# A change to a kernel

A Trainium2 kernel in raw Bass. Each change is traced through the code before it is run; then its result is given, and at the end why.

## The inputs

From the reference program:

~~~python
D_MODEL = 1024
BATCH = 1
SEQ = 2048
DEPTH = 1
DEC_BATCH = 8
DEC_SEQ = 1
PAST_LEN = 8192
PAGE_SIZE = 128
HEAD_DIM = 128
MIX_WIDTH = D_MODEL
GDN_HEADS = (MIX_WIDTH // 2) // HEAD_DIM
GDN_DK = HEAD_DIM
GDN_DV = HEAD_DIM
GDN_CONV = 4
GDN_CHUNK = 64
GDN_QK = GDN_HEADS * GDN_DK
GDN_V = GDN_HEADS * GDN_DV
GDN_CONV_CH = 2 * GDN_QK + GDN_V
DSA_HEADS = (MIX_WIDTH - GDN_V) // HEAD_DIM
DSA_KV_HEADS = 2
DSA_GROUP = DSA_HEADS // DSA_KV_HEADS
DSA_Q = DSA_HEADS * HEAD_DIM
DSA_KV = DSA_KV_HEADS * HEAD_DIM
IDX_HEADS = 8
IDX_DIM = 64
INDEX_W_SCALE = (IDX_HEADS * IDX_DIM) ** -0.5
TOPK_MAX = 256
Q_BLOCK = 128
NUM_BUCKETS = 32
MAX_DISTANCE = 128
D_FF = 2816
FFN_CONV = 3
EPS = 1e-6
_SPLIT_SIZES = (GDN_CONV_CH, GDN_V, GDN_HEADS, GDN_HEADS, DSA_Q, DSA_KV, DSA_KV, IDX_HEADS * IDX_DIM, IDX_DIM, IDX_HEADS)
D_IN = sum(_SPLIT_SIZES)
SPLIT_POINTS = tuple(int(p) for p in np.cumsum(_SPLIT_SIZES)[:-1])
kernel_name = 'hybrid_gdn_dsa_convffn_step'
~~~

The reference program's inputs, by name, type and shape:

~~~text
x_prompt: float32 [1, 2048, 1024]
x_sample: float32 [8, 1, 1024]
cache_k: float32 [1, 640, 128, 2, 128]
cache_v: float32 [1, 640, 128, 2, 128]
cache_idx_k: float32 [1, 640, 128, 64]
state_gdn: float32 [1, 8, 4, 128, 128]
state_gdn_conv: float32 [1, 8, 3, 1536]
state_ffn_conv: float32 [1, 8, 2, 5632]
page_table: int32 [8, 64]
rel_bias: float32 [32, 4]
norm_mix: float32 [1, 1024]
w_in: float32 [1, 1024, 3664]
gdn_conv_w: float32 [1, 4, 1536]
gdn_a_log: float32 [1, 4]
gdn_dt_bias: float32 [1, 4]
gdn_out_norm: float32 [1, 128]
q_norm: float32 [1, 128]
k_norm: float32 [1, 128]
w_out: float32 [1, 1024, 1024]
norm_ffn: float32 [1, 1024]
w_up: float32 [1, 1024, 5632]
ffn_conv_w: float32 [1, 3, 5632]
ffn_conv_b: float32 [1, 5632]
w_down: float32 [1, 2816, 1024]
~~~

## The kernel

This version passes the check below. Parts that the changes do not touch are left out, as marked.

~~~python
from contextlib import ExitStack, contextmanager
import math
import numpy as np
import concourse.bass as bass
from concourse import mybir
F32 = mybir.dt.float32
F32R = mybir.dt.float32r
BF16 = mybir.dt.bfloat16
I32 = mybir.dt.int32
U32 = mybir.dt.uint32
ALU = mybir.AluOpType
ACT = mybir.ActivationFunctionType
AX = mybir.AxisListType
ds = bass.ds
P = 128
SEQ, DEC, D = 2048, 8, 1024
KD = D // P
NT = SEQ // P
TILES = NT + 1
COLS = TILES * P
TOK = SEQ + DEC
HD = 128
GH = 4
QH, KVH = 4, 2
# ... lines 25 to 38 left out
FF = 2816
NF = FF // P
CONVW = CONV_CH // P
# ... lines 42 to 51 left out
BUCKETS = 32
def bucket_starts():
    n = np.arange(1, 256)
    half = BUCKETS // 2
# ... lines 56 to 61 left out
        self.eng, self.sem, self.n, self.base, self.per = eng, sem, 0, 0, None
# ... lines 63 to 75 left out
class Ctx:
    def __init__(self, nc, stack, name):
        self.nc, self.stack, self.name, self.all = nc, stack, name, []
    def sb(self, name, shape, dt=F32):
        return self.stack.enter_context(self.nc.sbuf_tensor(f"{self.name}_{name}", shape, dt))
    def ps(self, name, shape, dt=F32):
        return self.stack.enter_context(self.nc.psum_tensor(f"{self.name}_p_{name}", shape, dt))
    def sem(self, name):
        s = self.stack.enter_context(self.nc.semaphore(f"{self.name}_{name}"))
        self.all.append(s)
        return s
    def sems(self, name, n=2):
        return [self.sem(f"{name}{i}") for i in range(n)]
# ... lines 89 to 106 left out
        block = open_block(nc, stack, c)
        @block.gpsimd
        def _(pool):
            pool.memset(K.ident[:, :], 0.0).then_inc(s_base, 1)
            pool.memset(K.ones[:, :], 1.0).then_inc(s_base, 1)
            pool.memset(K.below[:, :], BIG).then_inc(s_base, 1)
            pool.wait_ge(s_base, 4 + 3)
            pool.affine_select(out=K.ident[:, :], in_=K.ident[:, :], compare_op=ALU.not_equal, fill=1.0,
                               base=0, pattern=[[-1, P]], channel_multiplier=1)
            pool.affine_select(out=K.upto[:, :], in_=K.ones[:, :], compare_op=ALU.is_ge, fill=0.0,
                               base=0, pattern=[[1, P]], channel_multiplier=-1)
            pool.affine_select(out=K.before[:, :], in_=K.ones[:, :], compare_op=ALU.is_gt, fill=0.0,
                               base=0, pattern=[[1, P]], channel_multiplier=-1)
            pool.affine_select(out=K.after[:, :], in_=K.ones[:, :], compare_op=ALU.is_gt, fill=0.0,
                               base=0, pattern=[[-1, P]], channel_multiplier=1)
            pool.affine_select(out=K.below[:, :], in_=K.below[:, :], compare_op=ALU.is_ge, fill=-BIG,
                               base=384, pattern=[[-1, 896]], channel_multiplier=1).then_inc(s_rel, 1)
            pool.drain()
        @block.sync
        def _(sp):
            credit(sp, c)
            sp.dma_start(K.rb[:, :, :], rel_bias.rearrange("(o b) h -> o b h", o=1).broadcast_to([P, BUCKETS, QH]))\
              .then_inc(s_load, 16)
            sp.wait_ge(s_load, 4 + 16)
# ... lines 131 to 136 left out
        last = dve.tensor_scalar(K.near[:, h, :], ge, diff[:, 0, h:h + 1], None, ALU.mult)
# ... lines 138 to 145 left out
def project(nc, K, x_prompt, x_sample, norm_mix, w_in):
    RING = 4
    with phase(nc, "proj") as (c, stack):
        x = [c.sb(f"x{b}", [P, D]) for b in range(RING)]
        junk = c.sb("junk", [P, D])
        stat = c.sb("stat", [P, 4, TILES])
        gain = c.sb("gain", [P, KD])
# ... lines 153 to 155 left out
        p_t = [c.ps(f"t{b}", [P, KD, P]) for b in range(2)]
        p_kv = [c.ps(f"kv{b}", [P, 512]) for b in range(2)]
        p_sm = [c.ps(f"sm{b}", [P, 512]) for b in range(2)]
        s_w, s_gain, s_sum, s_mean, s_root, s_inv, s_norm, s_turn, s_ht, s_mm, s_out, s_span, s_step = (
# ... lines 160 to 162 left out
        block = open_block(nc, stack, c)
# ... lines 164 to 166 left out
        def _(sp):
            for t in range(TILES):
                if t == 1:
                    sp.dma_start(gain[:, :], norm_mix.rearrange("(k p) -> p k", p=P), allow_slow_non_contiguous=True).then_inc(s_gain, 16)
                if t >= RING:
                    sp.wait_ge(s_turn, t - RING + 1)
                if t < NT:
                    sp.dma_start(x[t % RING][:, :], x_prompt[t * P:(t + 1) * P, :]).then_inc(s_load[t % RING], 16)
                else:
                    sp.dma_start(x[t % RING][0:DEC, :], x_sample).then_inc(s_load[t % RING], 16)
        @block.gpsimd
        def _(pool):
            pool.iota(span[:, :], pattern=[[-1, 256]], base=P, channel_multiplier=1, allow_small_or_imprecise_dtypes=True).then_inc(s_span, 1)
        @block.scalar
        def _(act):
            act.dma_start(w_kv[:, :, :], rows[:, :, C_K:C_IQ]).then_inc(s_w, 16)
            act.dma_start(w_small[:, :, 0:2 * GH], rows[:, :, C_AB:C_Q]).then_inc(s_w, 16)
            act.dma_start(w_small[:, :, 2 * GH:], rows[:, :, C_IK:D_IN]).then_inc(s_w, 16)
            for i in range(TILES + 4):
                t = stage(i)
                if t is not None:
                    act.wait_ge(s_load[t % RING], t // RING * 16 + 16)
                    if t:
                        act.wait_ge(s_sum, t)
                    act.activation(junk[:, :], x[t % RING][:, :], ACT.Square, accum_out=stat[:, 0, t:t + 1]).then_inc(s_sum, 1)
                t = stage(i - 1)
                if t is not None:
                    act.wait_ge(s_mean, t + 1)
                    act.activation(stat[:, 2, t:t + 1], stat[:, 1, t:t + 1], ACT.Sqrt).then_inc(s_root, 1)
                t = stage(i - 4)
                if t is not None:
                    act.wait_ge(s_mm, t + 1)
                    act.activation(K.k[:, t, :], p_kv[t % 2][:, 0:KVH * HD], ACT.Copy)
                    act.activation(K.v[:, t, :], p_kv[t % 2][:, KVH * HD:], ACT.Copy)
                    act.activation(K.small[:, t, :], p_sm[t % 2][:, 0:SMALL], ACT.Copy).then_inc(s_out, 1)
# ... lines 202 to 249 left out
def keys(nc, K, k_norm, outs):
    with phase(nc, "keys") as (c, stack):
        sq = c.sb("sq", [P, TILES * KVH, HD])
        stat = c.sb("stat", [P, 4, TILES * KVH])
        gain = c.sb("gain", [P, HD])
        st = [c.sb(f"st{b}", [P, 3, P]) for b in range(2)]
        p_t = [c.ps(f"t{b}", [P, 4, P]) for b in range(2)]
        s_w, s_step, s_mean, s_root, s_normed, s_store, s_high = (c.sem(n) for n in
                                                                  ("w", "step", "mean", "root", "normed", "store", "high"))
        s_st, s_turn, s_out = c.sem("st"), c.sem("turn"), c.sem("out")
        kk = K.k[:, :, :].rearrange("p t (g d) -> p (t g) d", g=KVH)
        block = open_block(nc, stack, c)
        @block.sync
        def _(sp):
            sp.dma_start(gain[:, :], k_norm.rearrange("(o d) -> o d", o=1).broadcast_to([P, HD])).then_inc(s_w, 16)
            small = K.small[:, :, 2 * GH:2 * GH + ID]
            sp.dma_start(K.d_v, K.v[:, 0:NT, :]).then_inc(s_store, 16)
            sp.dma_start(outs["p_idx"].rearrange("(t p) c -> p t c", p=P), small[:, 0:NT, :]).then_inc(s_store, 16)
            sp.dma_start(outs["s_idx"], K.small[0:DEC, NT, 2 * GH:2 * GH + ID]).then_inc(s_store, 16)
            sp.dma_start(outs["p_v"].rearrange("(t p) c -> p t c", p=P), K.v[:, 0:NT, :]).then_inc(s_store, 16)
            sp.dma_start(outs["s_v"], K.v[0:DEC, NT, :]).then_inc(s_store, 16)
            sp.wait_ge(s_normed, 1)
            sp.dma_start(outs["p_k"].rearrange("(t p) c -> p t c", p=P), K.k[:, 0:NT, :]).then_inc(s_store, 16)
            sp.dma_start(outs["s_k"], K.k[0:DEC, NT, :]).then_inc(s_store, 16)
            for q in range(4):
                sp.wait_ge(s_out, q * 4 + 4)
                sp.dma_start(K.d_kt[:, :, q * 512:(q + 1) * 512], K.kt[:, :, q * 512:(q + 1) * 512]).then_inc(s_store, 16)
            sp.wait_ge(s_store, 176)
# ... lines 278 to 303 left out
        def _(act):
            act.wait_ge(s_mean, 1)
            act.activation(stat[:, 2, :], stat[:, 1, :], ACT.Sqrt).then_inc(s_root, 1)
        @block.gpsimd
        def _(pool):
            pool.wait_ge(s_normed, 1)
            for t in range(TILES):
                if t >= 2:
                    pool.wait_ge(s_turn, t - 1)
                pool.tensor_copy(st[t % 2][:, 0:KVH, :], K.k[:, t, :].rearrange("p (g d) -> p g d", g=KVH))
                for half in range(2):
                    last = pool.tensor_copy(st[t % 2][:, KVH, half * ID:(half + 1) * ID], K.small[:, t, 2 * GH:2 * GH + ID])
                last.then_inc(s_st, 1)
        @block.tensor
        def _(pe):
            for t in range(TILES):
                pe.wait_ge(s_st, t + 1)
                if t >= 2:
                    pe.wait_ge(s_out, t - 1)
                for g in range(3):
                    last = pe.transpose(p_t[t % 2][:, g, :], st[t % 2][:, g, :], K.ident[:, :])
                last.then_inc(s_turn, 1)
def channels(nc, K, w_in, conv_w, conv_state, outs):
    WIDTH, BANKS = 412, 3
    ORDER = (4, 0, 1, 2, 3)
    NG = len(ORDER)
    cols_of = lambda idx: slice(ORDER[idx] * WIDTH, min((ORDER[idx] + 1) * WIDTH, TOK))
    IQS = IH // 2
    PLAIN = CONVW // 3
    PER = 3 + 2
# ... lines 334 to 344 left out
    with phase(nc, "chan") as (c, stack):
# ... lines 346 to 351 left out
        taps = c.sb("taps", [P, 4, CONVW])
# ... lines 353 to 355 left out
        s_taps, s_zero, s_step, s_state, s_past = (c.sem(n) for n in ("taps", "zero", "step", "state", "past"))
        s_held, s_iqst = c.sems("held"), c.sems("iqst", IQS)
        s_mm, s_high, s_lo, s_evac, s_hist, s_conv, s_silu = (c.sem(n) for n in ("mm", "high", "lo", "evac", "hist", "conv", "silu"))
        s_old, s_kept, s_tail = (c.sem(n) for n in ("old", "kept", "tail"))
        s_w, s_st = c.sems("w"), c.sems("st")
# ... lines 361 to 364 left out
        block = open_block(nc, stack, c)
# ... lines 366 to 368 left out
        def _(sp):
# ... lines 370 to 383 left out
            for u in range(FROM):
                g, m = divmod(u, IQS)
                cols, at = plain(g), m * WIDTH
                keep = min(cols.stop, SEQ) - cols.start
# ... lines 388 to 459 left out
        def _(act):
# ... lines 461 to 478 left out
            for u in range(FROM):
                g, m = divmod(u, IQS)
                cols, at = plain(g), m * WIDTH
                keep = min(cols.stop, SEQ) - cols.start
# ... lines 483 to 507 left out
        def _(dve):
# ... lines 509 to 526 left out
            for u in range(FROM):
                g, m = divmod(u, IQS)
                cols, at = plain(g), m * WIDTH
                keep = min(cols.stop, SEQ) - cols.start
# ... lines 531 to 540 left out
            for n in range(IQS, CHUNKS):
                for idx in range(NG):
# ... lines 543 to 546 left out
                    side.until(share(n * NG + idx, KD))
            side.rest()
LEVELS = 7
class Events(dict):
    def __init__(self, c):
        super().__init__()
        self.c = c
    def __missing__(self, name):
        self[name] = self.c.sem(name)
        return self[name]
PAIRS = DEC // 2
SIDE = 16
QUARTERS = 4
# ... lines 560 to 583 stand in the diff
                sp.dma_start(m[b][:, :, 0:n], K.d_mix[:, :, rows].rearrange("k p n -> p k n")).then_inc(s_m[b], 16)
                sp.wait_ge(s_norm[b], 4 + j)
                sp.wait_ge(s_st[b], 4 + j * 16)
                sp.dma_start(x[b][0:n, :], x_prompt[rows, :] if n == P else x_sample).then_inc(s_x[b], 16)
            def store(j, b, n=P):
                rows = ds(j * 256 + b * P, P) if n == P else slice(SEQ, TOK)
                sp.wait_ge(s_x2[b], 4 + j + 1)
                sp.dma_start(K.d_x2[rows, :], x[b][0:n, :]).then_inc(s_st[b], 16)
            load(0, 0)
            load(0, 1)
            with sp.Fori(0, LAST - 1) as j:
                for b in range(2):
                    store(j, b)
                    load(j + 1, b)
            store(LAST - 1, 0)
            load(LAST, 0, DEC)
            store(LAST - 1, 1)
            store(LAST, 0, DEC)
            sp.wait_ge(s_st[0], 4 + (LAST + 1) * 16)
# ... lines 603 to 624 stand in the diff
                multiply(j + 1, 0)
                turn(j, 1)
# ... lines 627 to 661 stand in the diff
                dve.tensor_tensor(x[b][:, :], p_y[b][:, :, :].rearrange("p a n -> p (a n)"), x[b][:, :], ALU.add)\
                   .then_inc(s_x2[b], 1)
                dve.wait_ge(s_sum[b], 4 + j + 1)
                dve.tensor_scalar(stat[b][:, 1:2], stat[b][:, 0:1], 1.0 / D, EPS, ALU.mult, ALU.add).then_inc(s_mean[b], 1)
# ... lines 666 to 685 stand in the diff
    ORDER = (4, 0, 1, 2, 3)
    cols_of = lambda g: slice(g * WIDTH, min((g + 1) * WIDTH, TOK))
    with phase(nc, "up") as (c, stack):
        two = lambda name, shape, dt=F32: [c.sb(f"{name}{b}", shape, dt) for b in range(2)]
        w = two("w", [P, KD, P])
        wh, wl = two("wh", [P, KD, P], F32R), two("wl", [P, KD, P], F32R)
        pre = two("pre", [P, 2 + TOK])
        acc = two("acc", [P, TOK])
        past = two("past", [P, 2, P])
        rows = c.sb("rows", [42, FF])
        slab = c.sb("slab", [P, 4, P])
        taps = c.sb("taps", [P, 4, 2, NF])
# ... lines 698 to 704 stand in the diff
        old = conv_state.rearrange("r (s m) -> r s m", s=2)
        block = open_block(nc, stack, c)
        @block.sync
        def _(sp):
            credit(sp, c)
            sp.sem_inc(S["free"], 4)
            def load(n, b):
                for s in range(2):
                    sp.wait_ge(s_wl[s], 4 + n)
                    sp.dma_start(w[s][:, :, :], wv[:, :, ds(n * P + s * FF, P)]).then_inc(s_w[s], 16)
                sp.wait_ge(S["hist"], 4 + n * 2 - 2)
                sp.dma_start(past[b][0:PAST, :, :], old[:, :, ds(n * P, P)]).then_inc(s_past[b], 16)
            def store(n):
                sp.wait_ge(S["res"], 4 + n + 1)
                sp.dma_start(K.d_act[ds(n, 1), :, :].rearrange("o p n -> (o p) n"), acc[1][:, :]).then_inc(s_st, 16)
            sp.wait_ge(S["zero"], 4 + 4)
            for s in range(2):
                sp.dma_start(w[s][:, :, :], wv[:, :, s * FF:s * FF + P]).then_inc(s_w[s], 16)
# ... lines 723 to 733 left out
            for s in range(2):
# ... lines 735 to 737 left out
                sp.dma_start(outs["s_fconv"][:, 1, cols], rows[o + 2:o + 2 + DEC, :]).then_inc(S["state"], 16)
            sp.dma_start(outs["s_fconv"][:, 0, :], conv_state.rearrange("(b j) n -> b j n", j=2)[:, 1, :])\
              .then_inc(S["state"], 16)
            sp.wait_ge(S["state"], 4 + 80)
            sp.wait_ge(s_st, 4 + NF * 16)
        @block.tensor
        def _(pe):
            pe.wait_ge(S["slab"], 4 + 64)
            for i in range(4):
                last = pe.transpose(p_taps[:, i, :], slab[:, i, :], K.ident[:, :])
            last.then_inc(S["tturn"], 1)
            def side(j, b, s):
                n = j * 2 + b
                pe.wait_ge(s_past[b], 4 + j * 16 + 16)
                pe.wait_ge(s_conv[s], 4 + n)
                pe.wait_ge(S["free"], 8 + n * 10 + s * 5 + 1)
                pe.transpose(p_x[s][:, 0, :], past[b][:, s, :], K.ident[:, :])
# ... lines 755 to 761 stand in the diff
                        pe.wait_ge(s_wl[s], 4 + n + 1)
# ... lines 763 to 768 stand in the diff
                                    last = pe.matmul(p_g[u][:, 0:cols.stop - cols.start], wp[s][:, k, :], hp[:, k, cols],
                                                     start=(k == 0 and m == 0), stop=(k == KD - 1 and m == 2))
# ... lines 771 to 776 stand in the diff
                act.wait_ge(s_w[s], 4 + n * 16 + 16)
                act.wait_ge(S["mm"], 4 + (n - 1) * 10 + s * 5 + 5)
                act.activation(wh[s][:, :, :], w[s][:, :, :], ACT.Copy).then_inc(s_wh[s], 1)
            def take(n, s, u):
                cols = cols_of(ORDER[u])
                act.wait_ge(S["mm"], 4 + n * 10 + s * 5 + u + 1)
                act.activation(pre[s][:, 2 + cols.start:2 + cols.stop], p_g[u][:, 0:cols.stop - cols.start], ACT.Copy)\
                   .then_inc(S["free"], 1)
            def copies(n, last):
                for s in range(2):
                    act.wait_ge(s_conv[s], 4 + n)
                    act.wait_ge(S["hist"], 4 + n * 2 + s - 1)
                    for u in range(5):
                        take(n, s, u)
                        if s == 1 and u == 2:
                            act.wait_ge(s_conv[0], 4 + n + 1)
# ... lines 793 to 801 stand in the diff
            copies(NF - 1, True)
        @block.gpsimd
        def _(pool):
            with pool.Fori(0, NF) as n:
                for s in range(2):
                    pool.wait_ge(s_wh[s], 4 + n + 1)
# ... lines 808 to 818 stand in the diff
            step = Steps(dve, S["step"])
            with dve.Fori(0, NF) as n:
                step.enter(n, 4, NF)
                for s in range(2):
                    tap = [taps[:, i, s, ds(n, 1)] for i in range(4)]
                    a, t, lead = acc[s][:, 0:SEQ], acc[s][:, SEQ:], s * 32
                    dve.wait_ge(S["free"], 8 + n * 10 + s * 5 + 5)
                    dve.wait_ge(S["hist"], 4 + n * 2 + s + 1)
                    if s == 0:
                        dve.wait_ge(S["res"], 4 + n)
                    else:
                        dve.wait_ge(s_st, 4 + n * 16)
# ... lines 831 to 841 left out
                dve.tensor_tensor(acc[1][:, :], acc[0][:, :], acc[1][:, :], ALU.mult).then_inc(S["res"], 1)
                step.leave()
def ffn_down(nc, K, w_down, outs):
    with phase(nc, "down") as (c, stack):
        H = D // 2
        CH = NF // 2
        TG = 4
        WIDE = TG * P
        NGRP = NT // TG
        PER = NT + 1
        RING, BANKS = 3, 8
        LAST = 2 * NGRP * CH
# ... lines 854 to 856 left out
        wh, wl = c.sb("wh", [P, NF, H], F32R), c.sb("wl", [P, NF, H], F32R)
# ... lines 858 to 860 left out
        p_y = [c.ps(f"y{b}", [P, H]) for b in range(BANKS)]
        s_w, s_next = c.sems("w", RING), c.sems("next", CH)
        s_a = c.sems("a", RING)
        s_x, s_st = c.sems("x", BANKS), c.sems("st", BANKS)
        s_wh, s_wl, s_ah, s_al, s_mm, s_y, s_sa, s_sah, s_sal = (
            c.sem(n) for n in ("wh", "wl", "ah", "al", "mm", "y", "sa", "sah", "sal"))
        block = open_block(nc, stack, c)
        step_of = lambda o, g, k: (o * NGRP + g) * CH + k
        def tiles(o, g):
            first = o * PER + (0 if g == 0 else 1 + g * TG)
# ... lines 871 to 874 left out
        cols_of = lambda i: slice(i // PER * H, (i // PER + 1) * H)
# ... lines 876 to 908 left out
        def _(act):
# ... lines 910 to 923 left out
            def high(t):
                act.wait_ge(s_a[t % RING], (t // RING + 1) * 16)
                if t >= RING:
                    act.wait_ge(s_mm, t - RING + 1)
                act.activation(ah[t % RING][:, :, :], a[t % RING][:, :, :], ACT.Copy).then_inc(s_ah, 1)
# ... lines 929 to 947 left out
        def _(pool):
            for t in range(LAST):
                pool.wait_ge(s_ah, t + 1)
                if t >= RING:
                    pool.wait_ge(s_mm, t - RING + 1)
                pool.tensor_tensor(al[t % RING][:, :, :], a[t % RING][:, :, :], ah[t % RING][:, :, :].bitcast(F32), ALU.subtract)\
                    .then_inc(s_al, 1)
                if t == 0:
                    pool.wait_ge(s_sah, 1)
                    pool.tensor_tensor(sal[:, :, :], sa[:, :, :], sah[:, :, :].bitcast(F32), ALU.subtract).then_inc(s_sal, 1)
# ... lines 958 to 984 left out
        def _(dve):
            def low(o, k):
                dve.wait_ge(s_wh, o * CH + k + 1)
                src = w_next[:, 2 * k:2 * k + 2, :] if o else w[k % RING][:, :, :]
                dve.tensor_tensor(wl[:, 2 * k:2 * k + 2, :], src, wh[:, 2 * k:2 * k + 2, :].bitcast(F32), ALU.subtract).then_inc(s_wl, 1)
            def add(o, g):
                dve.wait_ge(s_mm, step_of(o, g, CH - 1) + 1)
                for i in tiles(o, g):
                    n = rows_of(i)[1]
                    dve.wait_ge(s_x[i % BANKS], (i // BANKS + 1) * 16)
                    dve.tensor_tensor(x[i % BANKS][0:n, :], p_y[i % BANKS][0:n, :], x[i % BANKS][0:n, :], ALU.add).then_inc(s_y, 1)
            for k in range(CH):
                low(0, k)
            for g in range(NGRP - 1):
                add(0, g)
            for k in range(CH - 3):
                low(1, k)
            add(0, NGRP - 1)
            for k in range(CH - 3, CH):
                low(1, k)
            for g in range(NGRP):
                add(1, g)
PAIRED = NT // 2
class Select:
    RING = 3
    def __init__(self, c, K, pairs, stored, count):
        self.c, self.K, self.pairs, self.stored, self.count_for = c, K, list(pairs), stored, count
        two = lambda name, shape, dt=F32: [c.sb(f"{name}{b}", shape, dt) for b in range(2)]
# ... lines 1013 to 1023 left out
        self.S = {n: c.sem(f"sel_{n}") for n in "score relu sum own tried signs step left".split()}
# ... lines 1025 to 1029 left out
    def first(self, t):
        return sum(len(self.units(u)) for _, _, u in self.tiles() if u < t)
    def nth(self, t):
        return t - 2 * self.pairs[0]
    cols = staticmethod(lambda t, kc: slice(kc * 512, min(kc * 512 + 512, (t + 1) * P)))
# ... lines 1035 to 1045 left out
        for half in range(2):
# ... lines 1047 to 1049 left out
        S = self.S
# ... lines 1051 to 1068 left out
        S = self.S
# ... lines 1070 to 1086 left out
        S = self.S
# ... lines 1088 to 1106 left out
    def vector(self, dve):
        K, S = self.K, self.S
        trial, other, miss, count, signs = self.trial, self.other, self.miss, self.count, self.signs
        step = Chain(dve, S["step"])
        step(dve.tensor_scalar(self.iw[:, :, :], K.small[:, :, 2 * GH + ID:], INDEX_SCALE, None, ALU.mult))
        for p in self.pairs:
# ... lines 1113 to 1124 left out
                        dve.tensor_scalar(s[:, cols], r, w, None, ALU.mult).then_inc(S["sum"], 1)
# ... lines 1126 to 1138 left out
            for m in range(32):
                dve.wait_ge(S["tried"], q * 33 + m + 1)
                bit = 31 - m
                last = dve.tensor_scalar(self.tie[:, 0:na], self.sc[0][:, 0:na], trial[:, 0:1].bitcast(F32), None, ALU.is_ge, ALU.add,
                                         accum_out=count[:, 0:1])
# ... lines 1144 to 1186 left out
    def __init__(self, stream, total, first=1.0):
        self.stream, self.total, self.at, self.first, self.spent = stream, total, 0.0, first, 0.0
# ... lines 1189 to 1198 left out
        for _ in self.stream:
            pass
class Attention:
    RING, LAG, DEEP = 3, 2, 3
    W_S, W_T, W_E = 1.2, 1.2, 1.6
    def __init__(self, c, K, tiles):
        self.c, self.K, self.tiles = c, K, tiles
        self.NS = len(tiles) * QH
        most = (max(tiles) + 1) * P
        two = lambda name, shape, dt=F32: [c.sb(f"a_{name}{b}", shape, dt) for b in range(2)]
# ... lines 1209 to 1215 left out
        self.gain = c.sb("a_gain", [P, 1])
        self.sq = c.sb("a_sq", [P, QH, P])
        self.rq = c.sb("a_rq", [P, self.NS])
        self.bias, self.sums, self.inv = (c.sb(f"a_{n}", [P, self.NS]) for n in ("bias", "sums", "inv"))
        self.p_l = [c.ps(f"a_l{i}", [P, 512]) for i in range(2)]
        self.p_t, self.p_o = c.ps("a_t", [P, 4, P]), c.ps("a_o", [P, 512])
        self.S = {n: c.sem(f"a_{n}") for n in ("gain sq mean root scale consts qg lg evac max exp turn copied pv took step").split()}
        self.s_q, self.s_left, self.s_st = c.sems("a_q"), c.sems("a_left"), c.sems("a_st")
# ... lines 1224 to 1239 left out
        return sum(self.groups(m) for m in range(n))
# ... lines 1241 to 1247 left out
        K, S = self.K, self.S
# ... lines 1249 to 1286 left out
        K, S = self.K, self.S
# ... lines 1288 to 1361 left out
        K, S = self.K, self.S
# ... lines 1363 to 1417 left out
        part = self.rq[:, t * QH:(t + 1) * QH]
# ... lines 1419 to 1421 left out
        part = self.rq[:, t * QH:(t + 1) * QH]
        dve.wait_ge(self.S["copied"], i + 1)
        dve.tensor_scalar(part, part, EPS, None, ALU.add).then_inc(self.S["mean"], 1)
    def scale(self, dve, step, t):
        part = self.rq[:, t * QH:(t + 1) * QH]
        dve.wait_ge(self.S["root"], t + 1)
        step(dve.reciprocal(part, part))
        dve.tensor_scalar(part, part, SCALE, None, ALU.mult).then_inc(self.S["scale"], 1)
    def vector(self, dve):
        K, S = self.K, self.S
        step = Chain(dve, S["step"])
# ... lines 1433 to 1464 left out
        S = self.S
# ... lines 1466 to 1482 left out
class Delta:
# ... lines 1484 to 1488 left out
        self.c, self.K, self.out_gain, self.state_out = c, K, out_gain, state_out
        two = lambda name, shape: [c.sb(f"{name}{b}", shape) for b in range(2)]
# ... lines 1491 to 1496 left out
        self.st = c.sb("st", [P, 2, 24])
        self.gain = c.sb("gain", [P, 1])
        self.A, self.B = ([c.ps(f"{n}{b}", HW) for b in range(2)] for n in "AB")
        self.S = {n: c.sem(n) for n in ("gain zero gb sq ss sums root row er dif dec eup qd turnk kn kwd turnv vb back kh gram sys syst at "
                                        "first blank mask yv ycopy prod upd wt wtc vnew vnc kv kvo state osq mean oroot on outt res step").split()}
        self.s_raw, self.s_z, self.s_st = c.sems("ld"), c.sems("ldz"), c.sems("st")
# ... lines 1503 to 1512 left out
    low = staticmethod(lambda t: t[:, :, :].rearrange("p h n -> p (h n)")[:, 0:256])
    high = staticmethod(lambda t: t[:, :, :].rearrange("p h n -> p (h n)")[:, 256:512])
# ... lines 1515 to 1523 left out
        S, N = self.S, self.N
# ... lines 1525 to 1553 left out
    def tensor(self, pe, side, pairs):
        K, S, A, B = self.K, self.S, self.A, self.B
# ... lines 1556 to 1673 left out
        S, A, B, st = self.S, self.A, self.B, self.st
# ... lines 1675 to 1734 left out
        K, S = self.K, self.S
# ... lines 1736 to 1782 left out
        K, S, A, B, st = self.K, self.S, self.A, self.B, self.st
        step = Chain(dve, S["step"], self.steps)
# ... lines 1785 to 1837 left out
                dve.tensor_tensor(self.xt[b][:, :, :], self.wide(K.ident[:, :]), self.xt[b][:, :, :], ALU.subtract).then_inc(S["first"], 1)
# ... lines 1839 to 1867 left out
            dve.tensor_tensor(st[:, :, 16:20], st[:, :, 16:20], st[:, :, 0:4], ALU.add).then_inc(S["mean"], 1)
# ... lines 1869 to 1885 left out
        self.c, self.K, self.a_log, self.dt_bias = c, K, a_log, dt_bias
# ... lines 1887 to 1890 left out
        self.S = {n: c.sem(f"g_{n}") for n in "load step abs exp one ln g cum cum_exp iota sig alog diff freed ready".split()}
# ... lines 1892 to 1899 left out
        K, S, flat, x, pos, e, bias = self.K, self.S, self.flat, self.x, self.pos, self.e, self.bias
        step = Chain(dve, S["step"])
# ... lines 1902 to 1927 left out
        K = self.K
# ... lines 1929 to 1935 left out
        K, S, flat = self.K, self.S, self.flat
# ... lines 1937 to 1948 left out
        K, S, flat = self.K, self.S, self.flat
# ... lines 1950 to 1954 left out
    def __init__(self, eng, sem, n=0):
        self.eng, self.sem, self.n = eng, sem, n
# ... lines 1957 to 1960 left out
class Sample:
    R = GH * DEC
    UNITS, PER = PAIRS * PAGE // 8, PAGE // 8
# ... lines 1964 to 1971 left out
        self.c, self.K, self.ins, self.outs = c, K, ins, outs
# ... lines 1973 to 1987 left out
        self.q, self.qsq, self.inv = (c.sb(n, [P, QH, DEC]) for n in "q qsq inv".split())
# ... lines 1989 to 2000 left out
        self.S = {n: c.sem(f"s_{n}") for n in (
            "pid iq wd bd w wread turn copy score mul sum "
            "load state diag gates sq ss inv eg rs columns read vnew osq turned apart upd usum oss oinv ors mixed stored "
            "row total iota cut spread taken before left right box boxes spreadmm slots "
            "q asq ass ainv aroot newp newl lnread aturn acopy used maxed mturn mdiag mxb sub exp sums pv tot out outst step").split()}
# ... lines 2006 to 2008 left out
        self.part = [c.sb(f"part{b}", [P, 8, 2 * IH]) for b in range(2)]
# ... lines 2010 to 2012 left out
        self.st, self.vm = c.sb("st", [P, R, HD]), c.sb("vm", [R, R, HD])
# ... lines 2014 to 2318 left out
    def rule_vector(self, dve, step):
# ... lines 2320 to 2363 left out
        for i in range(R // 4):
            yield self.W_RULE
            dve.wait_ge(S["upd"], i + 1)
            part = st[:, i * 4:(i + 1) * 4, :].rearrange("p a v -> p (a v)")
# ... lines 2368 to 2437 left out
    def slot_tensor(self, pe):
# ... lines 2439 to 2444 left out
        for u in range(self.BOXES):
            i, half = divmod(u, 2)
# ... lines 2447 to 2614 left out
    def attend_vector(self, dve, step):
        K, S, bank, NC = self.K, self.S, self.bank, self.NC
        q, inv, ln, lg, mx, tot, share, bias, diff = self.q, self.inv, self.ln, self.lg, self.mx, self.tot, self.share, self.bias, self.diff
# ... lines 2618 to 2662 left out
        half = [lg[:, :, u, :, :].rearrange("p q i h -> p q (i h)") for u in range(2)]
# ... lines 2664 to 2710 left out
            def _(sp):
                gate.sync(sp)
                alongside(att.sync(sp, {-1: (0, 1), 6: (2,), 20: (3,)}), beside(sample.sync(sp)))
                att.finished(sp)
                sample.finished(sp)
            @block.tensor
            def _(pe):
                gate.tensor(pe)
                alongside(att.tensor(pe), beside(sample.tensor(pe)))
            @block.scalar
            def _(act):
                gate.scalar(act)
                alongside(att.scalar(act), beside(sample.scalar(act)))
            @block.gpsimd
            def _(pool):
                gate.gpsimd(pool)
                sample.begin(pool)
                alongside(att.gpsimd(pool), beside(sample.gpsimd(pool)))
            @block.vector
            def _(dve):
                gate.vector(dve)
                dve.wait_ge(gate.S["ready"], 1)
                alongside(att.vector(dve), beside(sample.vector(dve)))
# ... lines 2734 to 2740 left out
            def _(sp):
                rule.sync(sp, beside2(att2.sync(sp, {})), pairs)
                att2.finished(sp)
            @block.tensor
            def _(pe):
                rule.tensor(pe, beside2(att2.tensor(pe)), pairs)
            @block.scalar
            def _(act):
                rule.scalar(act, beside2(att2.scalar(act)), pairs)
            @block.gpsimd
            def _(pool):
                rule.gpsimd(pool, beside2(att2.gpsimd(pool)), pairs)
            @block.vector
            def _(dve):
                rule.vector(dve, beside2(att2.vector(dve)), pairs)
# ... lines 2756 to 2759 left out
def build(nc, ins, outs):
# ... lines 2761 to 2772 left out
    with ExitStack() as held:
        def keep(name, shape, dt=F32, stack=held):
            return stack.enter_context(nc.sbuf_tensor(name, shape, dt))
# ... lines 2776 to 2778 left out
        with ExitStack() as mixer:
# ... lines 2780 to 2799 left out
            with ExitStack() as rule:
                per_token = lambda name: keep(name, [P, TILES, GH], F32, rule)
                K.g, K.beta, K.decay_sum = per_token("g"), per_token("beta"), per_token("gc")
                K.kdec, K.bexp, K.glast = per_token("kdec"), per_token("bexp"), per_token("glast")
                K.join, K.join_t = keep("join", [P, LEVELS, P], F32, rule), keep("join_t", [P, LEVELS, P], F32, rule)
                K.state = keep("state", [P, GH, HD], F32, rule)
                K.q_gain = ins["q_norm"].rearrange("l (p o) -> (l p) o", o=1)
                K.taken, K.new_taken = keep("taken", [P, PAIRS, PAGE], F32, rule), keep("new_taken", [P, PAIRS], F32, rule)
                K.half, K.halves = keep("half", [P, 2], F32, rule), keep("halves", [P, P], F32, rule)
                K.page_before = keep("page_before", [P, P], F32, rule)
                K.row, K.dist = keep("row", [P, QUARTERS, PAIRS], I32, rule), keep("dist", [P, QUARTERS, PAIRS], F32, rule)
# ... lines 2811 to 2819 stand in the diff
class Held:
    pass
_OUTS = [("y_prompt", (1, SEQ, D)), ("y_sample", (DEC, 1, D)),
         ("p_k", (1, 1, SEQ, KVH, HD)), ("p_v", (1, 1, SEQ, KVH, HD)), ("p_idx", (1, 1, SEQ, ID)),
         ("p_gdn", (1, 1, GH, HD, HD)), ("p_gconv", (1, 1, 3, CONV_CH)), ("p_fconv", (1, 1, 2, 2 * FF)),
         ("s_k", (1, DEC, 1, KVH, HD)), ("s_v", (1, DEC, 1, KVH, HD)), ("s_idx", (1, DEC, 1, ID)),
         ("s_gdn", (1, DEC, GH, HD, HD)), ("s_gconv", (1, DEC, 3, CONV_CH)), ("s_fconv", (1, DEC, 2, 2 * FF))]
# ... lines 2827 to 2831 left out
_INS = ["x_prompt", "x_sample", "cache_k", "cache_v", "cache_idx_k", "state_gdn", "state_gdn_conv",
        "state_ffn_conv", "page_table", "rel_bias", "norm_mix", "w_in", "gdn_conv_w", "gdn_a_log", "gdn_dt_bias",
        "gdn_out_norm", "q_norm", "k_norm", "w_out", "norm_ffn", "w_up", "ffn_conv_w", "ffn_conv_b", "w_down"]
# ... lines 2835 to 2848 left out
~~~

## The check

Each version is built for the chip and then run in the instruction-level simulator with its race detector on. The run must end, and the outputs must be finite and agree with the reference within bounds. A version can fail by a data race, a semaphore race, a deadlock, NaN or inf, wrong values, a read of memory that it has not written, or a refusal by the build. The simulator fills memory that was never written with NaN and refuses most reads of bytes that still belong to an earlier tile.

## Change 1, to the kernel above

~~~diff
--- before.py
+++ after.py
@@ -560,24 +560,29 @@
 def mix(nc, K, x_prompt, x_sample, w_out, norm_ffn):
     with phase(nc, "mix") as (c, stack):
         two = lambda name, shape, dt=F32: [c.sb(f"{name}{b}", shape, dt) for b in range(2)]
-        w = c.sb("w", [P, KD, D])
-        m, x, xn = two("m", [P, KD, P]), two("x", [P, D]), two("xn", [P, D])
-        junk, h = c.sb("junk", [P, D], BF16), c.sb("h", [P, KD, P])
+        with ExitStack() as landing:
+            lands = Ctx(nc, landing, "mix")
+            w = lands.sb("w", [P, KD, D])
+            m = [lands.sb(f"m{b}", [P, KD, P]) for b in range(2)]
+        wl, ml = c.sb("wl", [P, KD, D], F32R), two("ml", [P, KD, P], F32R)
+        wh, mh, x = c.sb("wh", [P, KD, D], F32R), two("mh", [P, KD, P], F32R), two("x", [P, D])
+        xn = c.sb("xn", [P, D])
         stat = two("stat", [P, 4])
         gain = c.sb("gain", [P, KD])
         p_y = [c.ps(f"y{b}", [P, 2, 512]) for b in range(2)]
         p_t = [c.ps(f"t{b}", [P, KD, P]) for b in range(2)]
-        s_w = c.sem("w")
-        s_m, s_x, s_mm, s_x2, s_sum, s_mean, s_root, s_inv, s_norm, s_turn, s_ht, s_st = (
-            c.sems(n) for n in "m x mm x2 sum mean root inv norm turn ht st".split())
-        s_high, s_low = c.sem("high"), c.sem("low")
+        s_w = c.sems("w", KD)
+        s_gain, s_wh, s_wl = c.sem("gain"), c.sem("wh"), c.sem("wl")
+        s_m, s_mh, s_ml, s_x, s_mm, s_x2, s_sum, s_mean, s_root, s_inv, s_norm, s_ht, s_st = (
+            c.sems(n) for n in "m mh ml x mm two sum mean root inv norm ht st".split())
+        s_turn = c.sem("turn")
         block = open_block(nc, stack, c)
         LAST = NT // 2
         @block.sync
         def _(sp):
             credit(sp, c)
             sp.dma_start(gain[:, :], norm_ffn.rearrange("(k p) -> p k", p=P), allow_slow_non_contiguous=True)\
-              .then_inc(s_w, 16)
+              .then_inc(s_gain, 16)
             def load(j, b, n=P):
                 rows = ds(j * 256 + b * P, P) if n == P else slice(SEQ, TOK)
                 sp.wait_ge(s_mm[b], 4 + j)
@@ -603,22 +608,24 @@
             sp.wait_ge(s_st[1], 4 + LAST * 16)
         @block.tensor
         def _(pe):
-            def multiply(j, b):
-                pe.wait_ge(s_m[b], 4 + j * 16 + 16)
+            def multiply(j, b, first=False):
+                pe.wait_ge(s_ml[b], 4 + j + 1)
                 pe.wait_ge(s_x2[b], 4 + j)
                 for k in range(KD):
-                    for half in range(2):
-                        last = pe.matmul(p_y[b][:, half, :], m[b][:, k, :], w[:, k, half * 512:(half + 1) * 512],
-                                         start=(k == 0), stop=(k == KD - 1))
+                    if first:
+                        pe.wait_ge(s_wl, 4 + k + 1)
+                    for i, (mp, wp) in enumerate(((mh, wh), (mh, wl), (ml, wh))):
+                        for half in range(2):
+                            last = pe.matmul(p_y[b][:, half, :], mp[b][:, k, :], wp[:, k, half * 512:(half + 1) * 512],
+                                             start=(k == 0 and i == 0), stop=(k == KD - 1 and i == 2))
                 last.then_inc(s_mm[b], 1)
             def turn(j, b):
                 pe.wait_ge(s_norm[b], 4 + j + 1)
                 pe.wait_ge(s_ht[b], 4 + j)
                 for k in range(KD):
-                    last = pe.transpose(p_t[b][:, k, :], xn[b][:, k * P:(k + 1) * P], K.ident[:, :])
-                last.then_inc(s_turn[b], 1)
-            pe.wait_ge(s_w, 4 + 32)
-            multiply(0, 0)
+                    last = pe.transpose(p_t[b][:, k, :], xn[:, k * P:(k + 1) * P], K.ident[:, :])
+                last.then_inc(s_turn, 1)
+            multiply(0, 0, True)
             with pe.Fori(0, LAST) as j:
                 multiply(j, 1)
                 turn(j, 0)
@@ -627,35 +634,36 @@
             turn(LAST, 0)
         @block.scalar
         def _(act):
-            act.dma_start(w[:, :, :], w_out.rearrange("(k p) n -> p k n", p=P)).then_inc(s_w, 16)
+            for k in range(KD):
+                act.dma_start(w[:, k, :], w_out[k * P:(k + 1) * P, :]).then_inc(s_w[k], 16)
+            def split(j, b):
+                act.wait_ge(s_m[b], 4 + j * 16 + 16)
+                act.activation(mh[b][:, :, :], m[b][:, :, :], ACT.Copy).then_inc(s_mh[b], 1)
             def stats(j, b):
                 act.wait_ge(s_x2[b], 4 + j + 1)
-                act.activation(junk[:, :], x[b][:, :], ACT.Square, accum_out=stat[b][:, 0:1]).then_inc(s_sum[b], 1)
+                act.wait_ge(s_turn, 4 + j * 2 + b)
+                act.activation(xn[:, :], x[b][:, :], ACT.Square, accum_out=stat[b][:, 0:1]).then_inc(s_sum[b], 1)
                 act.wait_ge(s_mean[b], 4 + j + 1)
                 act.activation(stat[b][:, 2:3], stat[b][:, 1:2], ACT.Sqrt).then_inc(s_root[b], 1)
-            def high(j, b, n=P):
-                act.wait_ge(s_ht[b], 4 + j + 1)
-                act.activation(K.ht[:, :, ds(j * 256 + b * P, n)], h[:, :, 0:n], ACT.Copy).then_inc(s_high, 1)
+            split(0, 0)
+            for k in range(KD):
+                act.wait_ge(s_w[k], 4 + 16)
+                act.activation(wh[:, k, :], w[:, k, :], ACT.Copy).then_inc(s_wh, 1)
+            split(0, 1)
             stats(0, 0)
-            with act.Fori(0, LAST) as j:
+            with act.Fori(0, LAST - 1) as j:
+                split(j + 1, 0)
                 stats(j, 1)
-                high(j, 0)
+                split(j + 1, 1)
                 stats(j + 1, 0)
-                high(j, 1)
-            high(LAST, 0, DEC)
-        @block.gpsimd
-        def _(pool):
-            def low(j, b, n=P):
-                cols = ds(j * 256 + b * P, n)
-                pool.wait_ge(s_high, 4 + j * 2 + b + 1)
-                pool.tensor_tensor(K.hl[:, :, cols], h[:, :, 0:n], K.ht[:, :, cols].bitcast(F32), ALU.subtract).then_inc(s_low, 1)
-            with pool.Fori(0, LAST) as j:
-                low(j, 0)
-                low(j, 1)
-            low(LAST, 0, DEC)
+            split(LAST, 0)
+            stats(LAST - 1, 1)
+            stats(LAST, 0)
         @block.vector
         def _(dve):
-            dve.wait_ge(s_w, 4 + 32)
+            def lower(j, b):
+                dve.wait_ge(s_mh[b], 4 + j + 1)
+                dve.tensor_tensor(ml[b][:, :, :], m[b][:, :, :], mh[b][:, :, :].bitcast(F32), ALU.subtract).then_inc(s_ml[b], 1)
             def norm(j, b):
                 dve.wait_ge(s_x[b], 4 + j * 16 + 16)
                 dve.wait_ge(s_mm[b], 4 + j + 1)
@@ -666,20 +674,31 @@
                 dve.wait_ge(s_root[b], 4 + j + 1)
                 dve.reciprocal(stat[b][:, 3:4], stat[b][:, 2:3]).then_inc(s_inv[b], 1)
                 dve.wait_ge(s_inv[b], 4 + j + 1)
-                dve.wait_ge(s_turn[b], 4 + j)
-                dve.tensor_scalar(xn[b][:, :], x[b][:, :], stat[b][:, 3:4], None, ALU.mult).then_inc(s_norm[b], 1)
-            def scale(j, b):
-                dve.wait_ge(s_turn[b], 4 + j + 1)
-                dve.wait_ge(s_low, 4 + j * 2 + b)
-                dve.tensor_tensor(h[:, :, :], p_t[b][:, :, :],
-                                  gain[:, :].unsqueeze(2).broadcast_to([P, KD, P]), ALU.mult).then_inc(s_ht[b], 1)
+                dve.tensor_scalar(xn[:, :], x[b][:, :], stat[b][:, 3:4], None, ALU.mult).then_inc(s_norm[b], 1)
+            def scale(j, b, n=P):
+                dve.wait_ge(s_turn, 4 + j * 2 + b + 1)
+                dve.tensor_tensor(K.h_full[:, :, ds(j * 256 + b * P, n)], p_t[b][:, :, 0:n],
+                                  gain[:, :].unsqueeze(2).broadcast_to([P, KD, n]), ALU.mult).then_inc(s_ht[b], 1)
+            lower(0, 0)
+            for k in range(KD):
+                dve.wait_ge(s_wh, 4 + k + 1)
+                dve.tensor_tensor(wl[:, k, :], w[:, k, :], wh[:, k, :].bitcast(F32), ALU.subtract).then_inc(s_wl, 1)
+            lower(0, 1)
+            dve.wait_ge(s_gain, 4 + 16)
             norm(0, 0)
-            with dve.Fori(0, LAST) as j:
+            with dve.Fori(0, LAST - 1) as j:
+                lower(j + 1, 0)
                 norm(j, 1)
                 scale(j, 0)
+                lower(j + 1, 1)
                 norm(j + 1, 0)
                 scale(j, 1)
-            scale(LAST, 0)
+            lower(LAST, 0)
+            norm(LAST - 1, 1)
+            scale(LAST - 1, 0)
+            norm(LAST, 0)
+            scale(LAST - 1, 1)
+            scale(LAST, 0, DEC)
 def ffn_up(nc, K, w_up, conv_w, conv_b, conv_state, outs):
     PAST = DEC * 2
     WIDTH = 412
@@ -698,7 +717,7 @@
         p_g = [c.ps(f"g{g}", [P, 512]) for g in range(5)]
         p_x = [c.ps(f"x{s}", [P, 2, P]) for s in range(2)]
         p_taps = c.ps("taps", [P, 4, P])
-        S = {n: c.sem(n) for n in ("slab zero tturn taps mm free hist step silu res state").split()}
+        S = {n: c.sem(n) for n in ("parth partl slab zero tturn taps mm free hist step silu res state").split()}
         s_w, s_past, s_st = c.sems("w"), c.sems("past"), c.sem("st")
         s_wh, s_wl, s_conv = c.sems("wh"), c.sems("wl"), c.sems("conv")
         wv = w_up.rearrange("(k p) n -> p k n", p=P)
@@ -755,7 +774,7 @@
                 lead = s * 32
                 pe.transpose(p_x[s][0:lead + 2 + DEC, 1, :], pre[s][:, SEQ - lead:SEQ + 2 + DEC], K.ident[:, :])\
                   .then_inc(S["hist"], 1)
-            with pe.Fori(0, NF // 2) as j:
+            def channel_pair(j, first=False):
                 for b in range(2):
                     n = j * 2 + b
                     for s in range(2):
@@ -763,6 +782,8 @@
                         parts = ((wh, K.ht), (wh, K.hl), (wl, K.ht))
                         for u, g in enumerate(ORDER):
                             cols = cols_of(g)
+                            if first and b == 0 and s == 0:
+                                pe.wait_ge(S["partl"], 4 + u + 1)
                             pe.wait_ge(S["free"], 8 + n * 10 + s * 5 + u - 4)
                             for k in range(KD):
                                 for m, (wp, hp) in enumerate(parts):
@@ -771,6 +792,9 @@
                             last.then_inc(S["mm"], 1)
                             if u == 2:
                                 side(j, b, s)
+            channel_pair(0, True)
+            with pe.Fori(1, NF // 2) as j:
+                channel_pair(j)
         @block.scalar
         def _(act):
             def split(n, s):
@@ -793,9 +817,16 @@
                             act.activation(acc[0][:, :], acc[0][:, :], ACT.Silu).then_inc(S["silu"], 1)
                     if not last:
                         split(n + 1, s)
+            def part(u):
+                cols = cols_of(ORDER[u])
+                act.activation(K.ht[:, :, cols], K.h_full[:, :, cols], ACT.Copy).then_inc(S["parth"], 1)
+            part(0)
             for s in range(2):
                 act.wait_ge(s_w[s], 4 + 16)
                 act.activation(wh[s][:, :, :], w[s][:, :, :], ACT.Copy).then_inc(s_wh[s], 1)
+                part(1 + s)
+            part(3)
+            part(4)
             act.wait_ge(S["zero"], 4 + 4)
             with act.Fori(0, NF - 1) as n:
                 copies(n, False)
@@ -808,11 +839,18 @@
                     pool.tensor_tensor(wl[s][:, :, :], w[s][:, :, :], wh[s][:, :, :].bitcast(F32), ALU.subtract).then_inc(s_wl[s], 1)
         @block.vector
         def _(dve):
+            def lower(u):
+                cols = cols_of(ORDER[u])
+                dve.wait_ge(S["parth"], 4 + u + 1)
+                dve.tensor_tensor(K.hl[:, :, cols], K.h_full[:, :, cols], K.ht[:, :, cols].bitcast(F32), ALU.subtract)\
+                   .then_inc(S["partl"], 1)
             for s in range(2):
                 dve.memset(pre[s][:, 0:2], 0.0)
             dve.memset(slab[:, :, :], 0.0).then_inc(S["zero"], 2)
             for b in range(2):
                 dve.memset(past[b][:, :, :], 0.0).then_inc(S["zero"], 1)
+            for u in range(5):
+                lower(u)
             dve.wait_ge(S["tturn"], 4 + 1)
             dve.tensor_copy(taps[:, :, :, :].rearrange("p i s m -> p i (s m)"), p_taps[:, :, 0:2 * NF]).then_inc(S["taps"], 1)
             dve.wait_ge(S["taps"], 4 + 1)
@@ -2811,9 +2849,12 @@
                 K.empty = keep("empty", [P, QUARTERS, PAIRS], F32, rule)
                 heads(nc, K, ins, outs)
         with ExitStack() as hidden:
-            K.ht, K.hl = keep("ht_high", [P, KD, TOK], F32R, hidden), keep("ht_low", [P, KD, TOK], F32R, hidden)
+            with ExitStack() as whole:
+                K.h_full = keep("ht_full", [P, KD, TOK], F32, whole)
+            K.hl = keep("ht_low", [P, KD, TOK], F32R, hidden)
             mix(nc, K, ins["x_prompt"].rearrange("b t d -> (b t) d"), ins["x_sample"].rearrange("b t d -> (b t) d"),
                 ins["w_out"].rearrange("l k n -> (l k) n"), ins["norm_ffn"].rearrange("l d -> (l d)"))
+            K.ht = keep("ht_high", [P, KD, TOK], F32R, hidden)
             ffn_up(nc, K, ins["w_up"].rearrange("l k n -> (l k) n"), ins["ffn_conv_w"].rearrange("l j n -> (l j) n"),
                    ins["ffn_conv_b"].rearrange("l n -> (l n)"), ins["state_ffn_conv"].rearrange("l b j n -> (l b j) n"), outs)
         ffn_down(nc, K, ins["w_down"].rearrange("l f n -> (l f) n"), outs)
~~~

### Trace

1. The hunks, in order.
- `mix` allocation: `w`, `m0`, `m1` come from an inner `ExitStack` that closes at once; then `wl`, `ml`, `wh`, `mh` (F32R), `x`, one `xn`. `junk`, `h`, `s_high`, `s_low` go. `s_w` becomes 8 semaphores; `s_gain`, `s_wh`, `s_wl`, `s_mh`, `s_ml` are new; `s_turn` is single; label "x2" becomes "two".
- SP: the `gain` load increments `s_gain`.
- PE: three matmuls per k and half into `p_y[b]`; waits on `s_ml`, `s_wl`; `turn` reads `xn`.
- ACT: per-k `w` loads, `split`, `wh` copies; `stats` writes `xn`; `high` and the Pool block go.
- DVE: `lower`, `wl` subtraction, `scale` writes `K.h_full`; last trip peeled.
- `ffn_up`: `parth`, `partl`; first channel pair peeled; ACT `part` writes `K.ht`, DVE `lower` writes `K.hl`.
- `build`: `K.h_full` from a stack that closes at once; `K.hl` next; `K.ht` after `mix`.

2. Which names share bytes? `w` is 8·1024·4 = 32 KiB, `m0`, `m1` 4 KiB each. They are released when `with ExitStack() as landing` ends, before any instruction. The next requests are `wl` (32 KiB), `ml0`, `ml1` (4 KiB each): the same sizes in the same order. So `wl` lies on `w` and `ml[b]` on `m[b]`. Likewise `K.hl` ([P, 8, 2056], 65,792 bytes) lies on `K.h_full`. Space confirms this: in `ffn_up` three separate tensors take 197,376 bytes, and `pre` plus `acc` add 32,912, above 224 KiB (229,376). The Trainium skill does not say how released handles are treated.

3. `w`/`wl` in time. DMA writes `w[:, k, :]`, `s_w[k]` goes 4 → 20 (the base of 4 is taken to come from `credit`, whose lines are left out). ACT waits for 20, reads `w[:, k]`, increments `s_wh`. DVE waits `s_wh >= 4+k+1`, then runs `tensor_tensor(wl[:, k, :], w[:, k, :], wh[:, k, :]...)`, an exact element-for-element overwrite. Is `w[:, k]` read after `wl[:, k]` is written? No; `w[:, k+1]` is other bytes. PE reads `wl[:, k]` behind `s_wl >= 4+k+1`. Each read finds bytes last written under its own name.

4. `m`/`ml`, reuse. `load(j, b)` waits `s_mm[b] >= 4+j`, so PE's reads of `ml[b]`, `mh[b]` in trip j−1 are complete. `split` waits `s_m[b] >= 4+16j+16`, which carries that order to the `mh[b]` write. `lower` waits `s_mh[b] >= 4+j+1`; `multiply` waits `s_ml[b] >= 4+j+1`. For j=0,b=0: 20, 5, 5. For j=4,b=1: 84, 9, 9. Both loads at j ≤ 7 fill `m[b][:, :, 0:128]` whole, so nothing is left over on these trips.

5. The last trip, j = LAST = 8, b = 0. `load(LAST, 0, DEC)` writes only `m[0][:, :, 0:8]`. What holds columns 8:128? In trip (7,0), `lower` wrote all of `ml[0][:, :, :]` over those bytes. `split(LAST, 0)` reads `m[b][:, :, :]` whole, and `lower(LAST, 0)` does too. Columns 8:128 of each k were last written under `mix_ml0`, not `mix_m0`. The old code also read `m[0][:, k, :]` whole there, but found its own stale data from trip 7. The new read is ordered (`s_m[0] >= 148`) and finite, and those columns only feed output rows 8:128, which are not stored. It is still a read through `m0` of 8·120·4 bytes per partition that belong to another tensor. No printed line rewrites them under `m0`. This occurs on every schedule and is the kind of read the check names as refused.

6. One `xn`, three users; tile i = 2j+b. `stats` waits `s_turn >= 4+i`, so turns 0..i−1 have read `xn`. DVE writes `xn` after `s_sum`, `s_root` and `s_inv`, hence after the Square's write; this also replaces the dropped `s_turn[b]` wait. `turn` waits `s_norm[b]`. `s_turn` has one producer in tile order 0..16, and `scale` waits `4+i+1`, ending at 21 = 4+17. The chain closes.

7. Can the chain stall? DVE `lower(1,0)` needs `split(1,0)`, which needs `load(1,0)`. SP first runs `store(0,0)` (`s_x2[0] >= 5`, from `norm(0,0)`), then waits `s_mm[0] >= 5`; both are met earlier. The `m` DMA precedes the `s_norm` wait. `stats(0,1)` needs `turn(0,0)`, which follows `multiply(0,1)`, needing only `lower(0,1)`. `lower(1,1)` needs `load(1,1)`, after `store(0,1)` and `norm(0,1)`, earlier on DVE. At the tail: `split(8,0)`, `stats(7,1)`, `stats(8,0)` match `lower(8,0)`, `norm(7,1)`, `norm(8,0)`; `turn(8,0)` needs `s_ht[0] >= 12` from `scale(7,0)`, issued before `norm(8,0)`. No cycle.

8. Semaphore skipping. `s_mh[b]` cannot run two ahead, since the next `split` needs a load that needs `s_mm`, which needs `lower`. Beyond the base of 4, `s_wh`, `s_wl`, `parth`, `partl` each have one incrementing engine. Each `s_w[k]` has one DMA, which keeps to the one-semaphore-per-in-flight-slot advice of the Trainium skill, "DMA: Bandwidth & Descriptors". The label "two" avoids no printed clash and changes nothing.

9. PSUM. `half` 0 and 1 are separate 2 KiB banks; `start` is set at k=0, i=0 for each half, `stop` at k=7, i=2. Matmuls complete in program order per the Trainium skill, "PSUM — Partial Sum Buffer", so `last` covers all 48. `p_y[b]` is guarded by `s_x2[b] >= 4+j`, `p_t[b]` by `s_ht[b]`. F32R operand pairs are produced by ACT Copy and DVE subtract, both writing SBUF. `scale` has one PSUM input.

10. Removed blocks. `s_low` and `s_high` guarded `h`, which is gone. The `s_w >= 36` waits are replaced by `s_wl` and `s_gain >= 20`, the latter before any `scale`.

11. `ffn_up`. `scale` writes `K.h_full` columns 0:2048 and 2048:2056, all of TOK. Groups of 412 are disjoint; group 4 is 1648:2056. `part(u)` reads `h_full`, `lower(u)` waits `parth >= 4+u+1` and overwrites the same columns in place; other groups stay under `h_full` until their turn. PE waits `partl >= 4+u+1` for n=0, s=0, covering all five groups. ACT's `part` calls have no waits of their own, but `part(1)` to `part(4)` stand behind ACT's waits for the `w` loads; SP issues those loads behind its wait for `zero`, which DVE's memsets meet before the first `lower`, so nothing blocks. The phase boundary lines are left out.

12. Space in `mix`: 65,792 + 32,768·2 + 4,096·7 + small ≈ 160,100 bytes, well inside; outer tensors are left out. `ffn_up` holds the same two large tensors as before.

13. Weighing. Ordering, counts and values close. The remaining fault is step 5: `split(LAST, 0)` reads `m0` columns 8:128 that `ml0` last wrote, certain on every schedule. A refusal of released handles at build is possible but not supported by a printed line. The forecast is a refused read of another tensor's bytes in the last trip of `mix`.

Verdict before the run: it reads memory that it has not written, or goes out of bounds (chance of passing: 30 in 100).

### Result

The version read memory that it had not written, or went out of bounds.

~~~text
RuntimeError: Attempt to read data for sbuf tensor mix_m0 (id: 279) accessed memory that's potentially conflicting with
  - mix_ml0 (line 80, 
~~~

## Trying a fix

Step 5 found this: `mix_m0` is the tensor read, `mix_ml0` the conflicting one; the message is cut after "line 80, ". `split` and `lower` must cover only the `DEC` loaded columns on the last trip. `multiply` may stay whole, because `ml0` and `mh0` own the rest.

~~~diff
--- before.py
+++ after.py
@@ -637,7 +637,7 @@
             for k in range(KD):
                 act.dma_start(w[:, k, :], w_out[k * P:(k + 1) * P, :]).then_inc(s_w[k], 16)
-            def split(j, b):
+            def split(j, b, n=P):
                 act.wait_ge(s_m[b], 4 + j * 16 + 16)
-                act.activation(mh[b][:, :, :], m[b][:, :, :], ACT.Copy).then_inc(s_mh[b], 1)
+                act.activation(mh[b][:, :, 0:n], m[b][:, :, 0:n], ACT.Copy).then_inc(s_mh[b], 1)
             def stats(j, b):
                 act.wait_ge(s_x2[b], 4 + j + 1)
@@ -657,12 +657,12 @@
                 split(j + 1, 1)
                 stats(j + 1, 0)
-            split(LAST, 0)
+            split(LAST, 0, DEC)
             stats(LAST - 1, 1)
             stats(LAST, 0)
         @block.vector
         def _(dve):
-            def lower(j, b):
+            def lower(j, b, n=P):
                 dve.wait_ge(s_mh[b], 4 + j + 1)
-                dve.tensor_tensor(ml[b][:, :, :], m[b][:, :, :], mh[b][:, :, :].bitcast(F32), ALU.subtract).then_inc(s_ml[b], 1)
+                dve.tensor_tensor(ml[b][:, :, 0:n], m[b][:, :, 0:n], mh[b][:, :, 0:n].bitcast(F32), ALU.subtract).then_inc(s_ml[b], 1)
             def norm(j, b):
                 dve.wait_ge(s_x[b], 4 + j * 16 + 16)
@@ -694,5 +694,5 @@
                 norm(j + 1, 0)
                 scale(j, 1)
-            lower(LAST, 0)
+            lower(LAST, 0, DEC)
             norm(LAST - 1, 1)
             scale(LAST - 1, 0)
~~~

Both reads of `m0` in the last trip now touch only columns 0:8, which `load(LAST, 0, DEC)` wrote. Columns 8:128 of `mh0` and `ml0` keep finite values from trip 7 and feed only rows that are not stored. No count or allocation changes. The risks are an ownership test coarser than bytes, which would refuse the whole read of `ml0`, and an unseen fault in the `h_full` and `hl` overlap in `ffn_up`; neither seems likely. Chance of passing: 84 in 100.

The patched version passed the check.

The run confirms that the refused read is gone and that the `w`/`wl` and `h_full`/`hl` overlaps pass too; the patched version was not run on a chip. For the check the patch cures the fault: `split` and `lower` now read only what the short load wrote. By the code the stored outputs would be the same without it, so on a chip it changes no result. It adds no wait and gives up no overlap or part of the change. The `split` and `lower` hunks were not tested alone.

## Why change 1 failed

The deciding rule comes from the check: most reads of bytes that another tensor's write has taken over, such as the whole read of `m0` here, are refused, however well they are ordered. Before the change `m0` kept its bytes to itself while `mix` ran, so the whole read after the short load met only its own data. On a chip (not run) the code shows no harm to the result: the stale columns reach only rows that are not stored.

On a chip. Only the checker objects to this; by the code and the pages no harm to the result on a chip follows (not run).

The trace in hindsight. Step 5 decided the case, resting on the shared bytes of step 2. These were inferred from sizes and order; the message confirms them for `m0` and `ml0`.

Step 3 took the base of 4 from left-out lines, step 11 left the phase boundary open, and step 12 omitted the outer tensors. The doubt of steps 2 and 13 over released handles is settled: the build accepted them and the run began. The patched version passed with the `w`/`wl` and `h_full`/`hl` allocations unchanged, so the simulator found no fault in the uses that steps 3 and 11 trace.

To carry over. When a change places a second tensor on the bytes of a load buffer and overwrites it in place, check on every trip, above all a short last one, that no read under the first name covers bytes last written under the second.
